# A change to a kernel

A Trainium2 kernel in raw Bass. Each change is traced through the code before it is run; then its result is given, and at the end why.

## The inputs

From the reference program:

~~~python
D_MODEL = 1024
BATCH = 1
SEQ = 256
DEPTH = 2
DEC_BATCH = 8
DEC_SEQ = 8
PAST_LEN = 2048
PAGE_SIZE = 128
POOL_GROUPS = 4
POOL_GROUP_DIM = 128
POOL_WIDTH = POOL_GROUPS * POOL_GROUP_DIM
POOL_WINDOWS = (2, 4, 8, 16)
POOL_BUF = max(POOL_WINDOWS) - 1
POOL_OUT_GROUP = D_MODEL // POOL_GROUPS
CONV_WIDTH = 512
CONV_KERNEL = 31
CONV_BUF = CONV_KERNEL - 1
DN_HEADS = 4
DN_DK = 128
DN_DV = 128
DN_QK = DN_HEADS * DN_DK
DN_V = DN_HEADS * DN_DV
QKV_WIDTH = 2 * DN_QK + DN_V
SHORT_KERNEL = 4
SHORT_BUF = SHORT_KERNEL - 1
CHUNK = 64
N_BRANCH = 3
POOL_OFF = 0
CONV_A_OFF = POOL_OFF + POOL_WIDTH
CONV_B_OFF = CONV_A_OFF + CONV_WIDTH
QKV_OFF = CONV_B_OFF + CONV_WIDTH
Z_OFF = QKV_OFF + QKV_WIDTH
DNA_OFF = Z_OFF + DN_V
DNB_OFF = DNA_OFF + DN_HEADS
GATE_OFF = DNB_OFF + DN_HEADS
IN_COLS = GATE_OFF + N_BRANCH * D_MODEL
D_FF = 2816
N_EXPERTS = 8
TOP_K = 2
D_FF_EXPERT = 1408
N_DENSE = (DEPTH + 1) // 2
N_MOE = DEPTH // 2
DEEPNORM_ALPHA = (2 * DEPTH) ** 0.25
~~~

The reference program's inputs, by name, type and shape:

~~~text
x_prompt: float32 [1, 256, 1024]
x_sample: float32 [8, 8, 1024]
state_pool: float32 [2, 8, 15, 512]
state_conv: float32 [2, 8, 30, 512]
state_qkv_conv: float32 [2, 8, 3, 1536]
state_delta: float32 [2, 8, 4, 128, 128]
w_in: float32 [2, 1024, 6664]
w_pool: float32 [2, 4, 128, 256]
pool_scale: float32 [2, 1024]
w_dw: float32 [2, 31, 512]
b_dw: float32 [2, 512]
conv_ln_g: float32 [2, 512]
conv_ln_b: float32 [2, 512]
w_conv_out: float32 [2, 512, 1024]
w_short: float32 [2, 4, 1536]
a_log: float32 [2, 4]
dt_bias: float32 [2, 4]
dn_norm_g: float32 [2, 128]
w_dn_out: float32 [2, 512, 1024]
w_out: float32 [2, 1024, 1024]
ln1_g: float32 [2, 1024]
ln1_b: float32 [2, 1024]
ffn_wg: float32 [1, 1024, 2816]
ffn_wu: float32 [1, 1024, 2816]
ffn_wd: float32 [1, 2816, 1024]
w_router: float32 [1, 1024, 8]
b_router: float32 [1, 8]
moe_wg: float32 [1, 8, 1024, 1408]
moe_wu: float32 [1, 8, 1024, 1408]
moe_wd: float32 [1, 8, 1408, 1024]
ln2_g: float32 [2, 1024]
ln2_b: float32 [2, 1024]
~~~

## The kernel

This version passes the check below. Parts that the changes do not touch are left out, as marked.

~~~python
import numpy as np
DEPTH, D, SEQ, NSEQ, TS = 2, 1024, 256, 8, 8
T = SEQ + NSEQ * TS
KT = D // 128
H = 4
CK, SK_, PB = 31, 4, 15
CB, SB = CK - 1, SK_ - 1
FT = 11
NE = 8
CAP = 128
ALPHA = (2 * DEPTH) ** 0.25
CHUNK = 64
# ... lines 13 to 16 left out
N_QKV, N_AB, N_POOL, N_Z, N_G, N_YP, N_YC, N_YD, N_WO = 12, 8, 4, 4, 24, 1, 4, 4, 8
# ... lines 18 to 21 left out
U_YP = U_G + N_G
U_YC = U_YP + N_YP
U_YD = U_YC + N_YC
U_WO = U_YD + N_YD
NU = U_WO + N_WO
NB = (NU + 1) // 2
NOUT = 6 + 1 + H
FU = 2 * FT + 8
# ... lines 30 to 33 left out
WIN = 72
# ... lines 35 to 51 left out
def build(nc, io):
# ... lines 53 to 58 left out
    with ctx:
# ... lines 60 to 90 left out
        WAB, WRT, BRT = 0, 8 * KT, 8 * KT + NE * KT
# ... lines 92 to 99 left out
        (qxp, qxs, qh, qT, kT, vT, Z, S, oT, tp, ts, TEMP) = lay(
            max(E1, E2), ("qxp", [128, 2, SB + SEQ], f32), ("qxs", [128, 2, NSEQ, SB + TS], f32),
            ("qh", [128, 12, NSEQ, SB], f32),
            ("qT", [128, H, T], f32), ("kT", [128, H, T], f32), ("vT", [128, H, T], f32), ("Z", [128, H, T], f32),
            ("S", [128, H, 128], f32), ("oT", [128, H, T], f32),
            ("tp", [128, 12, SB], f32), ("ts", [128, 12, NSEQ, SB], f32))
# ... lines 106 to 120 left out
        (fh, fl, Hl, ACC) = lay(max(E1, FH), ("fh", [128, 3, FUNIT], f32r), ("fl", [128, 3, FUNIT], f32r),
                                ("Hl", [128, FT, T], f32r))
        (acc, gbc, E6) = lay(ACC, ("acc", [128, KT, T], f32), ("gbc", [128, NE, T], f32))
# ... lines 124 to 133 left out
        (sqx, _) = lay(sum(size(s) for s in ([1, NCON], [1, DEPTH, NPAR], [1, KT, T])), ("sqx", [128, KT, T], f32))
# ... lines 135 to 144 left out
        PS = [ctx.enter_context(nc.psum_tensor(f"ps{i}", [128, 512], f32)) for i in range(8)]
        def sem(name):
            return ctx.enter_context(nc.semaphore(name))
# ... lines 148 to 150 left out
        def ones(rows=128, n=128):
            return C("ones", rows).broadcast_to([rows, n])
# ... lines 153 to 157 left out
        def P(l, name, i=0):
            o, _ = PAR[name]
            return par[:, l, o + i:o + i + 1]
# ... lines 161 to 167 left out
        w_hi, w_lo, unit_done = sem("w_hi"), sem("w_lo"), sem("unit_done")
        first_in, first_hi, first_lo = sem("first_in"), sem("first_hi"), sem("first_lo")
        evict_act, evict_dve = sem("evict_act"), sem("evict_dve")
        hist_zero, vch, ach = sem("hist_zero"), sem("vch"), sem("ach")
        qc_done, qt_done, qs_done, sqr_done = sem("qc_done"), sem("qt_done"), sem("qs_done"), sem("sqr_done")
        ssq_done, nrm_root, nrm_inv = sem("ssq_done"), sem("nrm_root"), sem("nrm_inv")
        tails_done = sem("tails_done")
# ... lines 175 to 180 stand in the diff
        split_hi, split_lo = sem("split_hi"), sem("split_lo")
        yp_done, mix_done = sem("yp_done"), sem("mix_done")
        dmm, d_act, d_dve = sem("dmm"), sem("d_act"), sem("d_dve")
        gb_made, dif_made, kdec_made, eg_made = sem("gb_made"), sem("dif_made"), sem("kdec_made"), sem("eg_made")
        arg_made, dec_made, x0_made, y0_made = sem("arg_made"), sem("dec_made"), sem("x0_made"), sem("y0_made")
        s_zero, rms_sq, rms_sum, rms_inv, o_made = sem("s_zero"), sem("rms_sq"), sem("rms_sum"), sem("rms_inv"), sem("o_made")
        vblk_made = sem("vblk_made")
        fraw_in = [sem(f"fraw_in{i}") for i in range(5)]
        f_hi, f_lo, f_done = sem("f_hi"), sem("f_lo"), sem("f_done")
# ... lines 190 to 228 left out
        FIRST = [sum(len(groups_of(v)) for v in range(u)) for u in range(NU)]
# ... lines 230 to 232 left out
        def bank_free(eng, l, g):
            n = l * len(GROUPS) + g - 4
            if n >= 0:
                eng.wait_ge(*evicted(*divmod(n, len(GROUPS))))
        def gbank(l, g):
            return PS[(l * len(GROUPS) + g) % 4]
# ... lines 239 to 269 left out
        SPL, NSPL = {"d": 0, "c": 4, "o": 8, "m": 12, "x1": 20, "x2": 28}, 36
        def split(l, name, i):
            return 8 + l * NSPL + SPL[name] + i + 1
        def x_split(l):
            return 8 if l == 0 else split(l - 1, "x2", 7)
# ... lines 275 to 284 stand in the diff
            return ln_at(l, w) - l - (w > 0)
        def conved(l, i):
            return tap_added, tap_at(l, i, CK - 1)
        def tap_at(l, i, k):
            return (4 * l + i) * CK + k + 1
# ... lines 290 to 335 left out
        CHAIN = [(t, n) for t, n, _ in PROD if n != "rs" and not (t == 2 and n[0] in "bs")]
        total, done = sum(weight(t, n) for t, n in CHAIN), 0.0
# ... lines 338 to 389 left out
        def _(sp):
            def load_block(l, b):
                n = l * NB + b
                if n >= 3:
                    m, c = divmod(n - 3, NB)
                    sp.wait_ge(w_lo, m * NU + min(2 * c + 2, NU))
# ... lines 396 to 406 left out
            def load_experts(l):
                lo, hi = e_range(l)
                with sp.Fori(lo, hi) as e:
                    for i in range(FU):
# ... lines 411 to 417 left out
                        src = w[:, o:o + k * n].rearrange("p (k n) -> p k n", n=n)[:, :, 128 * c:128 * c + 128]
# ... lines 419 to 549 left out
        def _(act):
            steps = [0]
            def link(ins):
                steps[0] += 1
                ins.then_inc(ach, 1)
                act.wait_ge(ach, steps[0])
            def head(n):
                if n >= DEPTH * NU:
                    return
                if n == 0:
                    act.wait_ge(first_in, 16)
                    for c, done in ((slice(0, UNIT // 2), first_hi), (slice(UNIT // 2, UNIT), w_hi)):
                        act.activation(Wh[:, 0, c], raw[:, 0, 0, c], ACT.Copy).then_inc(done, 1)
# ... lines 563 to 566 left out
                if n >= 3:
                    act.wait_ge(unit_done, n - 2)
                act.activation(Wh[:, n % 3, :], raw[:, b % 3, u % 2, :], ACT.Copy).then_inc(w_hi, 1)
            def unit(l, u):
                if u >= U_YP:
                    return
                act.wait_ge(unit_done, l * NU + u + 1)
                bank = gbank(l, FIRST[u])
# ... lines 575 to 590 left out
                elif u < U_POOL:
                    i = (u - U_AB) // 2
                    if (u - U_AB) % 2 == 0:
                        act.activation(cxp[:, i, CB:], pr, ACT.Copy, scale=0.5)
                        act.activation(cxs[:, i, :, CB:], sa, ACT.Copy, scale=0.5).then_inc(evict_act, 1)
                    else:
                        if i:
                            act.wait_ge(glu_done, l * 4 + i)
                        act.activation(std[:, :], bank[:, 0:T], ACT.Tanh, scale=0.5).then_inc(evict_act, 1)
# ... lines 600 to 602 left out
                elif u < U_G:
# ... lines 604 to 607 left out
                    act.activation(sq[:, i % 2, :], bank[:, 0:T], ACT.Tanh, scale=0.5).then_inc(evict_act, 1)
                else:
                    act.activation(G[:, u - U_G, :], bank[:, 0:T], ACT.Tanh, scale=0.5).then_inc(evict_act, 1)
# ... lines 611 to 624 left out
            def tap(l, i, k):
# ... lines 626 to 635 left out
                ins = act.activation(dst[:, SEQ:T].rearrange("p (b t) -> p b t", b=NSEQ), cxs[:, i, :, k:k + TS], f,
                                     scale=w, **kw)
                ins.then_inc(tap_made, 1)
            def qact(l, i):
# ... lines 640 to 643 left out
                act.activation(yb[:, i % 2, :], dst, ACT.Tanh, scale=0.5).then_inc(qt_done, 1)
                if i < 8:
# ... lines 646 to 648 left out
                    act.activation(sq[:, i % 2, :], dst, ACT.Square).then_inc(sqr_done, 1)
            def root(l):
                act.wait_ge(ssq_done, 8 * (l + 1))
                act.activation(std[:, :], PS[4][:, 0:T], ACT.Sqrt, bias=4e-6).then_inc(nrm_root, 1)
            def ab_part(l, stage):
                if stage == 0:
                    act.wait_ge(ab_made, l + 1)
                    act.activation(std2[0:WIN, T:], PS[6][0:WIN, SEQ:T], ACT.Copy)
                    act.activation(std2[0:WIN, 0:T], PS[6][0:WIN, 0:T], ACT.Copy).then_inc(ab_moved, 1)
                    return
                act.wait_ge(ab_done, l + 1)
                for t in range(3):
                    ins = act.activation(ab[:, t, :], PS[7][:, WIN * t:WIN * t + 8], ACT.Copy)
                ins.then_inc(ab_copied, 1)
                act.wait_ge(ab_dve, 2 * l + 1)
                link(act.activation(tmp3[:, 1, :, :], tmp3[:, 0, :, :], ACT.Abs))
                link(act.activation(tmp3[:, 1, :, :], tmp3[:, 1, :, :], ACT.Exp, scale=-1.0))
                act.activation(tmp3[:, 1, :, :], tmp3[:, 1, :, :], ACT.Ln, bias=1.0).then_inc(ab_act, 1)
                act.activation(tmp3[:, 2, 0, :], par[:, l, PAR["a_log"][0]:PAR["a_log"][0] + 4], ACT.Exp).then_inc(ab_act, 1)
                act.activation(sc[:, 1, :, :], ab[:, :, 4:8], ACT.Tanh, scale=0.5).then_inc(ab_act, 1)
            def ln(l, w):
                k, n0 = 8, ln_at(l, w)
                src = (None, X, acc)[w]
                if w == 2:
# ... lines 673 to 688 stand in the diff
                    mhead(0)
# ... lines 690 to 697 stand in the diff
                    for m in range(4):
                        act.wait_ge(ln_norm, ln_at(l, 0) + m + 1)
                        act.activation(cacc[:, m, :], cacc[:, m, :], ACT.Identity, scale=P(l, "cg", m), bias=P(l, "cb", m))\
                            .then_inc(caff_done, 1)
                if stage == 2:
                    for m in range(4):
                        act.wait_ge(caff_done, l * 4 + m + 1)
                        if m < 2:
                            act.activation(sq[:, m, :], cacc[:, m, :], ACT.Tanh, scale=0.5).then_inc(csig, 1)
                if stage == 3:
                    for m in (2, 3):
                        act.wait_ge(csilu, l * 4 + m - 1)
                        act.activation(sq[:, m % 2, :], cacc[:, m, :], ACT.Tanh, scale=0.5).then_inc(csig, 1)
            def dsplit(l, i):
                if i == 3:
                    act.wait_ge(unit_done, l * NU + U_YP)
                act.wait_ge(d_made, 8 * (l + 1) if i < 3 else l * 8 + 2 * i + 2)
                act.activation(dh[:, i, :] if i < 3 else Xh[:, 7, :], dif[:, i, :], ACT.Copy).then_inc(split_hi, 1)
            def csplit(l):
                act.wait_ge(unit_done, l * NU + U_YP)
                for m in range(4):
                    act.wait_ge(csilu, l * 4 + m + 1)
                    act.activation(Xh[:, m, :], cacc[:, m, :], ACT.Copy, scale=0.5).then_inc(split_hi, 1)
            def delta(l, t, name):
# ... lines 722 to 724 left out
                own = slice(0, nb)
# ... lines 726 to 728 left out
                if name == "cm":
                    act.wait_ge(z_done, 4 * (l + 1))
                    for m in (0, 1):
                        act.wait_ge(ln_cent, ln_at(l, 0) + m + 1)
                        act.activation(sq[:, m % 2, :], cacc[:, m, :], ACT.Square).then_inc(ln_sq, 1)
                elif name == "cv":
                    act.activation(std[:, :], b[:, 0:T], ACT.Sqrt, scale=1.0 / 512, bias=1e-5).then_inc(inc, 1)
                elif name == "rs":
                    act.activation(std[:, :], b[:, 0:T], ACT.Sqrt, scale=1.0 / 128, bias=1e-6).then_inc(inc, 1)
# ... lines 738 to 747 left out
                elif name == "NT":
                    act.activation(NT[:, own, :], b4, ACT.Copy).then_inc(inc, 1)
                    for m in (2, 3) if t == 2 else ():
                        act.wait_ge(ln_cent, ln_at(l, 0) + m + 1)
                        act.wait_ge(ln_sqs, sqs_at(l, 0) + m - 1)
                        act.activation(sq[:, m % 2, :], cacc[:, m, :], ACT.Square).then_inc(ln_sq, 1)
# ... lines 754 to 766 left out
                elif name == "o":
# ... lines 768 to 770 left out
                    for h in range(H):
                        if h >= 2:
                            act.wait_ge(rms_sum, l * 2 + h - 1)
                        act.activation(sq[:, h % 2, :], oT[:, h, :], ACT.Square).then_inc(rms_sq, 1)
            def exps(l, t):
# ... lines 776 to 779 left out
                act.activation(dec[:, own, :], dec[:, own, :], ACT.Exp, scale=-1.0).then_inc(dec_made, 1)
                act.activation(eg[:, own, :], b4, ACT.Exp).then_inc(consumed(j)[0], 1)
                act.activation(decT[:, own, :], decT[:, own, :], ACT.Exp).then_inc(eg_made, 1)
            def rms(l, h):
                act.wait_ge(o_made, l * 4 + h + 1)
                act.activation(Xh[:, 4 + h, :], oT[:, h, :], ACT.Copy).then_inc(split_hi, 1)
            def mix(l, m):
                act.wait_ge(mix_done, l * 8 + m + 1)
                act.activation(Mh[:, m, :], G[:, m, :], ACT.Copy).then_inc(split_hi, 1)
            def fhead(e, i):
                w = UNIT if i < 2 * FT else FUNIT
                act.wait_ge(fraw_in[i % 5], e * (FU // 5 * 16) + (i // 5 + 1) * 16)
                act.wait_ge(f_done, e * FU + (i + 1))
                act.activation(fh[:, i % 3, 0:w], fraw[:, i % 5, 0:w], ACT.Copy).then_inc(f_hi, 1)
            def ffn(l):
                lo, hi = e_range(l)
                def hhead(e, j):
                    if l == 0:
                        act.wait_ge(f_uev, e * FT + (2 + j + 1))
                    else:
                        act.wait_ge(f_h, (e - lo) * FT + (j + 1))
                    act.activation(Hh[:, j, :], hf[:, j % 2, :], ACT.Copy).then_inc(f_hhi, 1)
                def one(e):
                    for j in range(FT):
# ... lines 804 to 806 left out
                        act.wait_ge(f_done, e * FU + (3 + 2 * j + 1))
# ... lines 808 to 826 left out
            def gates_everywhere():
                for t in range(3):
                    for half in range(2):
                        act.wait_ge(gb_done, 2 * t + half + 1)
# ... lines 831 to 839 left out
            def experts():
# ... lines 841 to 844 left out
                for q in range(6):
                    half, t = divmod(q, 3)
# ... lines 847 to 852 left out
                for half in range(2):
                    act.wait_ge(x0_mm, half + 1)
                    act.activation(xf[:, 512 * half:512 * half + 512], PS[1 - half][:, :], ACT.Copy).then_inc(x0_moved, 1)
# ... lines 856 to 895 left out
            for m in range(KT):
                if m % 4 == 0:
                    act.wait_ge(xa_in if m < 4 else xb_in, 16)
                act.activation(Xh[:, m, :], X[:, m, :], ACT.Copy).then_inc(split_hi, 1)
                if m % 4 == 3:
                    head(m // 4)
            for l in range(DEPTH):
# ... lines 903 to 936 left out
                else:
                    router(l)
                    experts()
                    with act.If(overflow(act)):
                        act.wait_ge(m_acc, 4 * NE)
                        for m in range(KT):
                            act.activation(Xh[:, m, :], X[:, m, :], ACT.Copy).then_inc(split_hi, 1)
                        gates_everywhere()
                        ffn(l)
                ln(l, 2)
        @block.tensor
        def _(pe):
            def mm3(out, wh, wl, xh, xl, start, stop):
# ... lines 950 to 959 stand in the diff
                    pe.wait_ge(w_lo, n + 1)
                if u < U_YP or u >= U_WO:
                    xh, xl = (Xh, Xl) if u < U_YP else (Mh, Ml)
                    if p == 0:
                        bank_free(pe, l, g)
                    for k in (2 * p, 2 * p + 1):
                        if u == 0:
                            pe.wait_ge(split_lo, x_split(l) - KT + k + 1)
                        if u == U_WO:
                            pe.wait_ge(split_lo, split(l, "m", k))
                        c = slice(128 * k, 128 * k + 128)
                        ins = mm3(gbank(l, g)[:, 0:T], hi[:, c], lo[:, c], xh[:, k, :], xl[:, k, :], k == 0, k == KT - 1)
                elif u == U_YP:
                    for m in (2 * p, 2 * p + 1):
                        pe.wait_ge(split_lo, split(l, "d", m // 2))
                        bank_free(pe, l, g + m)
                        c = slice(128 * m, 128 * m + 128)
                        xh, xl = (dh[:, p, :], dl[:, p, :]) if p < 3 else (Xh[:, 7, :], Xl[:, 7, :])
                        mm3(gbank(l, g + m)[:, 0:T], hi[:, c], lo[:, c], xh, xl, True, True).then_inc(yp_seen, 1)
                    if p == 3:
                        pe.wait_ge(yp_seen, (l + 1) * 8)
                        pe.sem_inc(unit_done, 1)
                    return
                else:
                    k0 = 0 if u < U_YD else 4
                    m = p // 2
                    if p % 2 == 0:
                        bank_free(pe, l, g + m)
                    for k in (2 * (p % 2), 2 * (p % 2) + 1):
                        if m == 0 and u in (U_YC, U_YD):
                            pe.wait_ge(split_lo, split(l, "c" if u < U_YD else "o", k))
                        c = slice(512 * m + 128 * k, 512 * m + 128 * k + 128)
                        ins = mm3(gbank(l, g + m)[:, 0:T], hi[:, c], lo[:, c], Xh[:, k0 + k, :], Xl[:, k0 + k, :],
                                  k == 0, k == 3)
                if p == 3:
                    ins.then_inc(unit_done, 1)
            def ssq(l, i):
                if (l, i) == (0, 0):
                    pe.wait_ge(con_in, 48)
# ... lines 999 to 1004 stand in the diff
                    ins = pe.matmul(bank[0:WIN, 0:T], wsm[:, at + 8 * k:at + 8 * k + WIN], X[:, k, :], start=(k == 0),
                                    stop=(k == KT - 1))
                ins.then_inc(made, 1)
            def by_token(bank, done, twice):
                for t in range(3):
                    if t == 2 and twice:
                        ins = pe.transpose(bank[:, WIN * t:WIN * t + WIN], std2[0:WIN, 128 * t:128 * t + 128], C("ident", WIN)[:, 0:WIN])
                    else:
                        ins = pe.transpose(bank[0:rows(t), WIN * t:WIN * t + WIN], std[0:WIN, cols(t)],
                                           C("ident", WIN)[:, 0:WIN])
                ins.then_inc(done, 1)
            def ab_part(l, stage):
                if stage == 0:
                    pe.wait_ge(state_in, 48 * (l + 1))
                    eight(WAB, PS[6], shifts(l, 1) - KT if l else 0, ab_made)
# ... lines 1020 to 1022 left out
            def ln(l, w):
                k, n0 = 8, ln_at(l, w)
                if w == 1:
                    pe.wait_ge(*evicted(l, FIRST[U_WO + 6]))
                    pe.wait_ge(xsum, (l + 1) * (KT - 2))
                    last = X[:, KT - 1, :]
# ... lines 1029 to 1035 stand in the diff
                else:
# ... lines 1037 to 1044 stand in the diff
                if j % len(PROD) >= 4:
                    pe.wait_ge(*consumed(j - 4))
                b = dbank(j)
                p = "s" if t == 2 else "p"
                cum = C("cum_" + p)
                heads = range(blocks(t))
                def out4(h, n):
                    return b[:, n * h:n * h + n]
                if name == "cm":
                    for m in range(4):
                        pe.wait_ge(*conved(l, m))
                        ins = pe.matmul(b[:, 0:T], ones(), cacc[:, m, :], start=(m == 0), stop=(m == 3))
                elif name == "cv":
                    for m in range(4):
                        pe.wait_ge(ln_sq, ln_at(l, 0) + m + 1)
                        ins = pe.matmul(b[:, 0:T], ones(), sq[:, m % 2, :], start=(m == 0), stop=(m == 3))
# ... lines 1061 to 1068 left out
                elif name[0] == "n":
                    pe.wait_ge(nrm_inv, l + 1)
                    ins = pe.matmul(b[:, 0:T], spread(int(name[1])), rstd[:, :], start=True, stop=True)
# ... lines 1072 to 1087 left out
                elif name in ("kt", "vt"):
# ... lines 1089 to 1091 left out
                    src = kT if name == "kt" else vT
# ... lines 1093 to 1175 left out
                else:
                    h, half = int(name[1]), int(name[2])
# ... lines 1178 to 1183 left out
            def router(l):
                eight(WRT, PS[6], shifts(l, 2) - KT, rt_made)
                for q in range(6):
                    half, t = divmod(q, 3)
# ... lines 1188 to 1205 left out
            def experts():
# ... lines 1207 to 1293 left out
                for half in range(2):
                    pe.wait_ge(x0_moved, half + 1)
# ... lines 1296 to 1351 left out
            def ffn(l):
                lo, hi = e_range(l)
                with pe.Fori(lo, hi) as e:
                    for i in range(FU):
# ... lines 1356 to 1362 left out
                        else:
                            pe.wait_ge(f_dev, e * 8 + (8 + p - 2 * FT + 1))
                        if i == 1:
                            continue
                        n, xh, xl = (KT, Xh, Xl) if i < 2 * FT else (FT, Hh, Hl)
# ... lines 1368 to 1384 stand in the diff
                                pe.wait_ge(split_lo, split(l, "x1", k))
                            if i == 2 * FT:
                                pe.wait_ge(f_hlo, e * FT + (2 + k + 1))
                            c = slice(128 * k, 128 * k + 128)
                            ins = mm3(PS[i % 6][:, 0:T], fh[:, i % 3, c], fl[:, i % 3, c], xh[:, k, :], xl[:, k, :],
                                      k == 0, k == n - 1)
                        ins.then_inc(f_done, 1)
            pe.sem_inc(f_done, 3)
# ... lines 1393 to 1395 left out
            for l in range(DEPTH):
# ... lines 1397 to 1417 left out
        def _(dve):
# ... lines 1419 to 1423 left out
            def link(ins):
                dve.wait_ge(vch, step(ins))
            def seqs(ap):
                return ap.rearrange("p (b t) -> p b t", b=NSEQ)
            def qconv(l, i):
# ... lines 1429 to 1432 left out
                last = {}
                for k in range(SK_):
                    w = P(l, "w_short", SK_ * i + k)
                    for part in (0, 1):
                        src = qxp[:, s, k:k + SEQ] if part == 0 else qxs[:, s, :, k:k + TS]
                        out = dst[:, at_head(h, 0, SEQ)] if part == 0 else seqs(dst[:, at_head(h, SEQ, T - SEQ)])
                        if k:
                            dve.wait_ge(vch, last[part])
# ... lines 1441 to 1447 left out
                dve.wait_ge(vch, last[0])
# ... lines 1449 to 1454 left out
            def glu(l, i):
# ... lines 1456 to 1458 left out
                dve.scalar_tensor_tensor(out=cxs[:, i, :, CB:], in0=seqs(std[:, SEQ:T]), scalar=1.0,
                                         in1=cxs[:, i, :, CB:], op0=ALU.add, op1=ALU.mult).then_inc(glu_done, 1)
            def z_silu(l, i):
                dve.wait_ge(*evicted(l, U_Z + i))
                dve.scalar_tensor_tensor(out=Z[:, i, :], in0=sq[:, i % 2, :], scalar=1.0, in1=Z[:, i, :],
                                         op0=ALU.add, op1=ALU.mult).then_inc(z_done, 1)
            def ab_part(l):
                a = PAR["dt"][0]
                dve.wait_ge(ab_copied, l + 1)
                dve.tensor_tensor(tmp3[:, 0, :, :], ab[:, :, 0:4], over(par[:, l, a:a + 4], 3), ALU.add).then_inc(ab_dve, 1)
# ... lines 1469 to 1478 left out
            def root(l):
                dve.wait_ge(nrm_root, l + 1)
                dve.reciprocal(rstd[:, :], std[:, :]).then_inc(nrm_inv, 1)
            summed = [0]
            def pool(l, i, part, s):
                w, n = WINDOWS[i], PB + (SEQ if part == 0 else TS)
                d, levels = dif[:, i, :], WINDOWS[i].bit_length() - 1
                src = pxp[:, i, :] if part == 0 else pxs[:, i, :, :]
                def at(ap, a, b):
# ... lines 1488 to 1497 left out
                if s < levels:
                    lo, cur = 2 ** (s + 1) - 1, bufs[(s - 1) % 2] if s else src
                    ins = dve.tensor_tensor(at(bufs[s % 2], lo, n), at(cur, lo, n), at(cur, lo - 2 ** s, n - 2 ** s), ALU.add)
                elif s == levels:
                    out = d[:, 0:SEQ] if part == 0 else seqs(d[:, SEQ:T])
                    ins = dve.scalar_tensor_tensor(out=out, in0=at(whole_sum, PB, n), scalar=1.0 / w, in1=at(src, PB, n),
                                                   op0=ALU.mult, op1=ALU.subtract)
# ... lines 1505 to 1507 left out
                else:
                    ins = dve.tensor_tensor(d[:, 0:16], spare, src[:, PB:PB + 16], ALU.subtract)
# ... lines 1510 to 1512 left out
                    summed[0] = step(ins)
            def frest(e, i):
                w = UNIT if i < 2 * FT else FUNIT
                dve.wait_ge(f_hi, e * FU + (i + 1))
                dve.tensor_tensor(fl[:, i % 3, 0:w], fraw[:, i % 5, 0:w],
# ... lines 1518 to 1572 stand in the diff
            def cnorm(l, stage):
                n0 = ln_at(l, 0)
                if stage == 0:
                    dve.wait_ge(*read(l, 2, "cv"))
                    dve.wait_ge(ln_cent, n0 + 4)
                    link(dve.reciprocal(rstd[:, :], std[:, :]))
                    for m in range(4):
                        dve.tensor_tensor(cacc[:, m, :], cacc[:, m, :], rstd[:, :], ALU.mult).then_inc(ln_norm, 1)
                if stage == 3:
                    for m in range(4):
                        dve.wait_ge(csig, l * 4 + m + 1)
                        dve.scalar_tensor_tensor(out=cacc[:, m, :], in0=sq[:, m % 2, :], scalar=1.0, in1=cacc[:, m, :],
                                                 op0=ALU.add, op1=ALU.mult).then_inc(csilu, 1)
            def dsplit(l, i):
                dve.wait_ge(split_hi, split(l, "d", i))
                lo, hi = (dl[:, i, :], dh[:, i, :]) if i < 3 else (Xl[:, 7, :], Xh[:, 7, :])
                dve.tensor_tensor(lo, dif[:, i, :], hi.bitcast(f32), ALU.subtract).then_inc(split_lo, 1)
            def csplit(l):
                for m in range(4):
                    dve.wait_ge(split_hi, split(l, "c", m))
                    dve.scalar_tensor_tensor(out=Xl[:, m, :], in0=cacc[:, m, :], scalar=0.5,
                                             in1=Xh[:, m, :].bitcast(f32), op0=ALU.mult, op1=ALU.subtract)\
                        .then_inc(split_lo, 1)
# ... lines 1596 to 1600 left out
            def delta(l, t, name):
# ... lines 1602 to 1620 left out
                elif name == "rs":
                    dve.wait_ge(*read(l, t, "rs"))
                    dve.reciprocal(rstd[:, :], std[:, :]).then_inc(rms_inv, 1)
# ... lines 1624 to 1628 left out
                elif name == "cm":
                    for m in range(4):
# ... lines 1631 to 1633 left out
                        if m < 3:
                            ins.then_inc(ln_cent, 1)
                    link(ins)
                    dve.sem_inc(ln_cent, 1)
                    dve.sem_inc(inc, 1)
                elif name == "gc":
                    dve.wait_ge(*read(l, t, "gc"))
                    dve.tensor_tensor(scal(7), scal(4), scal(3), ALU.subtract).then_inc(dif_made, 1)
# ... lines 1642 to 1681 left out
                elif name[0] in "xy":
# ... lines 1683 to 1688 left out
                    dve.tensor_tensor(m[:, own, :], m[:, own, :], b4, ALU.add).then_inc(inc, 1)
                elif name in ("p0", "p1"):
                    q = slice(64 * int(name[1]), 64 * int(name[1]) + 64)
                    dve.wait_ge(*read(l, t, "u"))
                    dve.tensor_tensor(vn[q, :, :], uu[q, :, :], b4[q], ALU.subtract).then_inc(inc, 1)
# ... lines 1694 to 1702 left out
                elif name == "p":
# ... lines 1704 to 1706 left out
                    at = [a.rearrange("p h (i n) -> p h i n", i=NSEQ) for a in (by_head(uf), oT[:, :, cols(t)])]
# ... lines 1708 to 1714 left out
                elif name[0] == "s":
                    h, half = int(name[1]), int(name[2])
# ... lines 1717 to 1732 left out
            def wrest(n):
                if n >= DEPTH * NU:
                    return
                if n == 0:
                    for c, made, done in ((slice(0, UNIT // 2), first_hi, first_lo), (slice(UNIT // 2, UNIT), w_hi, w_lo)):
                        dve.wait_ge(made, 1)
                        dve.tensor_tensor(Wl[:, 0, c], raw[:, 0, 0, c], Wh[:, 0, c].bitcast(f32), ALU.subtract).then_inc(done, 1)
                    return
                l, u = divmod(n, NU)
                b = l * NB + u // 2
                dve.wait_ge(w_hi, n + 1)
                dve.tensor_tensor(Wl[:, n % 3, :], raw[:, b % 3, u % 2, :],
                                  Wh[:, n % 3, :].bitcast(f32), ALU.subtract).then_inc(w_lo, 1)
# ... lines 1746 to 1784 left out
            def ffn(l):
                lo, hi = e_range(l)
                def rest(e, j):
                    dve.wait_ge(f_hhi, e * FT + (j + 1))
                    dve.tensor_tensor(Hl[:, j, :], hf[:, j % 2, :], Hh[:, j, :].bitcast(f32), ALU.subtract).then_inc(f_hlo, 1)
# ... lines 1790 to 1868 left out
            def experts(l):
# ... lines 1870 to 1894 left out
                def add(pair, m):
# ... lines 1896 to 2046 left out
    put("before", np.tile((np.arange(NE)[None, :] < np.arange(NE)[:, None]).astype(np.float32).ravel(), (128, 1)))
# ... lines 2048 to 2087 left out
                        ("ln2_g", _tiles(a["ln2_g"][l])), ("ln2_b", _tiles(a["ln2_b"][l])),
# ... lines 2089 to 2124 left out
~~~

## The check

Each version is built for the chip and then run in the instruction-level simulator with its race detector on. The run must end, and the outputs must be finite and agree with the reference within bounds. A version can fail by a data race, a semaphore race, a deadlock, NaN or inf, wrong values, a read of memory that it has not written, or a refusal by the build. The simulator fills memory that was never written with NaN and refuses most reads of bytes that still belong to an earlier tile.

## Change 1, to the kernel above

~~~diff
--- before.py
+++ after.py
@@ -175,6 +175,8 @@
         ab_done, ab_copied, ab_act, ab_dve = sem("ab_done"), sem("ab_copied"), sem("ab_act"), sem("ab_dve")
         glu_done, tap_made, tap_added, z_done, d_made = sem("glu_done"), sem("tap_made"), sem("tap_added"), sem("z_done"), sem("d_made")
         ln_sum, ln_cent, ln_sq, ln_sqs = sem("ln_sum"), sem("ln_cent"), sem("ln_sq"), sem("ln_sqs")
+        a_cent, a_sq, a_sqs, a_std = sem("a_cent"), sem("a_sq"), sem("a_sqs"), sem("a_std")
+        a_norm, a_aff, a_hi, a_lo = sem("a_norm"), sem("a_aff"), sem("a_hi"), sem("a_lo")
         ln_std, ln_norm, aff_done, caff_done = sem("ln_std"), sem("ln_norm"), sem("aff_done"), sem("caff_done")
         yp_seen = sem("yp_seen")
         csig, csilu = sem("csig"), sem("csilu")
@@ -275,10 +277,13 @@
         LNT = [4, 8, 8]
         def ln_at(l, w):
             return l * sum(LNT) + sum(LNT[:w])
+        HALF_A, HALF_B = slice(0, T // 2), slice(T // 2, T)
+        def a_at(l, w):
+            return 8 * (2 * l + w - 1)
         def shifts(l, w):
             return 16 * l + 8 * (w - 1)
         def ln_banks(l, w):
-            return (gbank(l, FIRST[U_WO + 5]), gbank(l, FIRST[U_WO + 6])) if w == 1 else (PS[6], PS[7])
+            return [gbank(l, FIRST[U_WO + i]) for i in (5, 6, 4)] if w == 1 else [PS[6], PS[7], PS[5]]
         def router_next(l, w):
             return (l, w) == (DEPTH - 1, 1)
         def sqs_at(l, w):
@@ -673,16 +678,26 @@
                     head((l + 1) * NU)
                     head((l + 1) * NU + 1)
                 act.activation(warm[:, :], C("ones", 1), ACT.Sqrt)
+                a0, eps = a_at(l, w), 4e-5 if w == 1 else 1e-5
+                squares, squares_a = ln_banks(l, w)[1:]
                 for m in range(k):
+                    act.wait_ge(a_cent, a0 + m + 1)
+                    act.activation(sqx[:, m, HALF_A], src[:, m, HALF_A], ACT.Square).then_inc(a_sq, 1)
+                for m in range(k):
+                    if m == 2:
+                        act.wait_ge(a_sqs, a0 + k)
+                        act.activation(std[:, HALF_A], squares_a[:, HALF_A], ACT.Sqrt, scale=1.0 / (128 * k), bias=eps).then_inc(a_std, 1)
                     act.wait_ge(ln_cent, n0 + m + 1)
-                    act.activation(sqx[:, m, :], src[:, m, :], ACT.Square).then_inc(ln_sq, 1)
+                    act.activation(sqx[:, m, HALF_B], src[:, m, HALF_B], ACT.Square).then_inc(ln_sq, 1)
                 act.wait_ge(ln_sqs, sqs_at(l, w) + k)
-                act.activation(std[:, :], ln_banks(l, w)[1][:, 0:T], ACT.Sqrt, scale=1.0 / (128 * k),
-                               bias=(4e-5 if w == 1 else 1e-5)).then_inc(ln_std, 1)
+                act.activation(std[:, HALF_B], squares[:, HALF_B], ACT.Sqrt, scale=1.0 / (128 * k), bias=eps).then_inc(ln_std, 1)
                 if (l, w) == (DEPTH - 1, 2):
                     for m in range(k):
+                        act.wait_ge(a_norm, a0 + m + 1)
+                        act.activation(X[:, m, HALF_A], X[:, m, HALF_A], ACT.Identity, bias=P(l, "ln2_b", m))
+                    for m in range(k):
                         act.wait_ge(ln_norm, n0 + m + 1)
-                        act.activation(X[:, m, :], X[:, m, :], ACT.Identity, bias=P(l, "ln2_b", m)).then_inc(aff_done, 1)
+                        act.activation(X[:, m, HALF_B], X[:, m, HALF_B], ACT.Identity, bias=P(l, "ln2_b", m)).then_inc(aff_done, 1)
                     return
                 if w == 1 and l:
                     act.wait_ge(out_done, (l + 1) * NOUT * 16)
@@ -690,8 +705,12 @@
                     mhead(1)
                     return
                 for m in range(k):
+                    act.wait_ge(a_norm, a0 + m + 1)
+                    act.activation(Xh[:, m, HALF_A], X[:, m, HALF_A], ACT.Identity, bias=P(l, ("ln1_b", "ln2_b")[w - 1], m))\
+                        .then_inc(a_hi, 1)
+                for m in range(k):
                     act.wait_ge(ln_norm, n0 + m + 1)
-                    act.activation(Xh[:, m, :], X[:, m, :], ACT.Identity, bias=P(l, ("ln1_b", "ln2_b")[w - 1], m))\
+                    act.activation(Xh[:, m, HALF_B], X[:, m, HALF_B], ACT.Identity, bias=P(l, ("ln1_b", "ln2_b")[w - 1], m))\
                         .then_inc(split_hi, 1)
             def cnorm(l, stage):
                 if stage == 1:
@@ -950,10 +969,33 @@
                 pe.matmul(out, wl, xh, start=start, stop=False)
                 pe.matmul(out, wh, xl, start=False, stop=False)
                 return pe.matmul(out, wh, xh, start=False, stop=stop)
+            def half(l, u, k0, cut):
+                n = l * NU + u
+                for k in (k0, k0 + 1):
+                    if cut == HALF_A:
+                        pe.wait_ge(a_lo, a_at(l - 1, 2) + k + 1)
+                    else:
+                        pe.wait_ge(split_lo, x_split(l) - KT + k + 1)
+                    c = slice(128 * k, 128 * k + 128)
+                    ins = mm3(gbank(l, FIRST[u])[:, cut], Wh[:, n % 3, c], Wl[:, n % 3, c], Xh[:, k, cut], Xl[:, k, cut],
+                              k == 0, k == KT - 1)
+                return ins
             def part(l, u, p):
                 n = l * NU + u
                 g = FIRST[u]
                 hi, lo = Wh[:, n % 3, :], Wl[:, n % 3, :]
+                if l and u < 2:
+                    if p == 0:
+                        pe.wait_ge(w_lo, n + 1)
+                        bank_free(pe, l, g)
+                    half(l, u, 2 * p, HALF_A)
+                    if (u, p) == (1, 3):
+                        for k0 in range(0, KT, 2):
+                            for v in range(2):
+                                ins = half(l, v, k0, HALF_B)
+                                if k0 == KT - 2:
+                                    ins.then_inc(unit_done, 1)
+                    return
                 if n == 0 and p == 0:
                     pe.wait_ge(first_lo, 1)
                 elif p == (0 if n else 2):
@@ -999,6 +1041,17 @@
                 pe.wait_ge(sqr_done, l * 8 + i + 1)
                 pe.matmul(PS[4][:, 0:T], picked(i), sq[:, i % 2, :], start=(i == 0), stop=(i == 7)).then_inc(ssq_done, 1)
             def eight(at, bank, x_ready, made):
+                if at != WAB:
+                    for k in range(KT):
+                        pe.wait_ge(a_aff, k + 1)
+                        pe.matmul(bank[0:WIN, HALF_A], wsm[:, at + 8 * k:at + 8 * k + WIN], X[:, k, HALF_A], start=(k == 0),
+                                  stop=(k == KT - 1))
+                    for k in range(KT):
+                        pe.wait_ge(aff_done, x_ready + k + 1)
+                        ins = pe.matmul(bank[0:WIN, HALF_B], wsm[:, at + 8 * k:at + 8 * k + WIN], X[:, k, HALF_B], start=(k == 0),
+                                        stop=(k == KT - 1))
+                    ins.then_inc(made, 1)
+                    return
                 for k in range(KT):
                     if x_ready:
                         pe.wait_ge(aff_done, x_ready + k + 1)
@@ -1029,7 +1082,7 @@
                 else:
                     pe.wait_ge(acc_summed, l + 1)
                     last = acc[:, KT - 1, :]
-                total, squares = ln_banks(l, w)
+                total, squares, squares_a = ln_banks(l, w)
                 pe.matmul(total[:, 0:T], ones(), rstd[:, :], start=True, stop=False)
                 if w == 1:
                     pe.wait_ge(*evicted(l, FIRST[U_WO + 7]))
@@ -1037,8 +1090,12 @@
                     pe.wait_ge(acc_ready, l + 1)
                 pe.matmul(total[:, 0:T], ones(), last, start=False, stop=True).then_inc(ln_sum, 1)
                 for m in range(k):
+                    pe.wait_ge(a_sq, a_at(l, w) + m + 1)
+                    pe.matmul(squares_a[:, HALF_A], ones(), sqx[:, m, HALF_A], start=(m == 0), stop=(m == k - 1))\
+                        .then_inc(a_sqs, 1)
+                for m in range(k):
                     pe.wait_ge(ln_sq, n0 + m + 1)
-                    pe.matmul(squares[:, 0:T], ones(), sqx[:, m, :], start=(m == 0), stop=(m == k - 1))\
+                    pe.matmul(squares[:, HALF_B], ones(), sqx[:, m, HALF_B], start=(m == 0), stop=(m == k - 1))\
                         .then_inc(ln_sqs, 1)
             def delta(l, t, name):
                 j = number(l, t, name)
@@ -1368,17 +1425,21 @@
                         pe.wait_ge(f_lo, e * FU + (5 + i + 1))
                         if i == 0:
                             pe.wait_ge(f_dev, e * 8 + 4)
-                            for k0 in range(0, KT, 2):
-                                for j in range(2):
-                                    if k0 == 0 and j:
-                                        pe.wait_ge(f_lo, e * FU + (5 + 2))
-                                    for k in (k0, k0 + 1):
-                                        pe.wait_ge(split_lo, split(l, "x1", k))
-                                        c = slice(128 * k, 128 * k + 128)
-                                        ins = mm3(PS[j][:, 0:T], fh[:, j, c], fl[:, j, c], xh[:, k, :], xl[:, k, :],
-                                                  k == 0, k == KT - 1)
-                                    if k0 == KT - 2:
-                                        ins.then_inc(f_done, 1)
+                            for cut in (HALF_A, HALF_B):
+                                for k0 in range(0, KT, 2):
+                                    for j in range(2):
+                                        if k0 == 0 and j:
+                                            pe.wait_ge(f_lo, e * FU + (5 + 2))
+                                        for k in (k0, k0 + 1):
+                                            if l == 0 and cut == HALF_A:
+                                                pe.wait_ge(a_lo, a_at(l, 1) + k + 1)
+                                            else:
+                                                pe.wait_ge(split_lo, split(l, "x1", k))
+                                            c = slice(128 * k, 128 * k + 128)
+                                            ins = mm3(PS[j][:, cut], fh[:, j, c], fl[:, j, c], xh[:, k, cut], xl[:, k, cut],
+                                                      k == 0, k == KT - 1)
+                                        if k0 == KT - 2 and cut == HALF_B:
+                                            ins.then_inc(f_done, 1)
                             continue
                         for k in range(n):
                             if i == 0:
@@ -1518,55 +1579,71 @@
                                   fh[:, i % 3, 0:w].bitcast(f32), ALU.subtract).then_inc(f_lo, 1)
             def ln(l, w):
                 k, n0 = 8, ln_at(l, w)
-                src = (None, X, acc)[w]
+                src, a0 = (None, X, acc)[w], a_at(l, w)
+                if w == 2:
+                    wrest((l + 1) * NU)
                 dve.wait_ge(ln_sum, 2 * l + w)
                 total = ln_banks(l, w)[0]
+                def centred(m, cut):
+                    return dve.scalar_tensor_tensor(out=src[:, m, cut], in0=total[:, cut], scalar=-1.0 / (128 * k),
+                                                    in1=src[:, m, cut], op0=ALU.mult, op1=ALU.add)
                 for m in range(k):
                     if w == 1:
                         dve.wait_ge(*evicted(l, FIRST[U_WO + m]))
                     else:
                         dve.wait_ge(acc_ready, l + 1)
-                    dve.scalar_tensor_tensor(out=src[:, m, :], in0=total[:, 0:T], scalar=-1.0 / (128 * k), in1=src[:, m, :],
-                                             op0=ALU.mult, op1=ALU.add).then_inc(ln_cent, 1)
+                    centred(m, HALF_A).then_inc(a_cent, 1)
+                for m in range(k):
+                    centred(m, HALF_B).then_inc(ln_cent, 1)
                 if (l, w) == (0, 1):
                     dve.wait_ge(out_done, (l + 1) * NOUT * 16)
                     frest(0, 1)
                 if w == 2:
-                    wrest((l + 1) * NU)
                     wrest((l + 1) * NU + 1)
+                gain, bias = ("ln1_g", "ln1_b") if w == 1 else ("ln2_g", "ln2_b")
+                last, routed = (l, w) == (DEPTH - 1, 2), router_next(l, w)
+                def scaled(m, cut, norm):
+                    dve.scalar_tensor_tensor(out=X[:, m, cut], in0=src[:, m, cut], scalar=P(l, gain, m), in1=rstd[:, cut],
+                                             op0=ALU.mult, op1=ALU.mult).then_inc(norm, 1)
+                def shifted(m, cut, norm, n, aff):
+                    dve.wait_ge(norm, n + m + 1)
+                    dve.tensor_scalar(X[:, m, cut], X[:, m, cut], P(l, bias, m), None, ALU.add).then_inc(aff, 1)
+                def rest(m, cut, hi, n, lo):
+                    dve.wait_ge(hi, n)
+                    dve.scalar_tensor_tensor(out=Xl[:, m, cut], in0=X[:, m, cut], scalar=P(l, bias, m),
+                                             in1=Xh[:, m, cut].bitcast(f32), op0=ALU.add, op1=ALU.subtract).then_inc(lo, 1)
+                dve.wait_ge(a_std, 2 * l + w)
+                dve.wait_ge(a_cent, a0 + k)
+                link(dve.reciprocal(rstd[:, HALF_A], std[:, HALF_A]))
+                for m in range(k):
+                    scaled(m, HALF_A, a_norm)
+                    if m and routed:
+                        shifted(m - 1, HALF_A, a_norm, a0, a_aff)
+                    elif m and not last:
+                        rest(m - 1, HALF_A, a_hi, a0 + m, a_lo)
+                if routed:
+                    shifted(k - 1, HALF_A, a_norm, a0, a_aff)
+                elif not last:
+                    rest(k - 1, HALF_A, a_hi, a0 + k, a_lo)
                 dve.wait_ge(ln_std, 2 * l + w)
                 dve.wait_ge(ln_cent, n0 + k)
-                link(dve.reciprocal(rstd[:, :], std[:, :]))
-                gain, bias = ("ln1_g", "ln1_b") if w == 1 else ("ln2_g", "ln2_b")
-                def scaled(m):
-                    dve.scalar_tensor_tensor(out=X[:, m, :], in0=src[:, m, :], scalar=P(l, gain, m), in1=rstd[:, :],
-                                             op0=ALU.mult, op1=ALU.mult).then_inc(ln_norm, 1)
-                def shifted(m):
-                    dve.wait_ge(ln_norm, n0 + m + 1)
-                    dve.tensor_scalar(X[:, m, :], X[:, m, :], P(l, bias, m), None, ALU.add).then_inc(aff_done, 1)
-                def rest(m):
-                    dve.wait_ge(split_hi, split(l, "x1" if w == 1 else "x2", m))
-                    dve.scalar_tensor_tensor(out=Xl[:, m, :], in0=X[:, m, :], scalar=P(l, bias, m),
-                                             in1=Xh[:, m, :].bitcast(f32), op0=ALU.add, op1=ALU.subtract).then_inc(split_lo, 1)
-                if (l, w) == (DEPTH - 1, 2):
-                    for m in range(k):
-                        scaled(m)
-                elif router_next(l, w):
-                    scaled(0)
-                    for m in range(1, k):
-                        scaled(m)
-                        shifted(m - 1)
-                    shifted(k - 1)
-                else:
-                    scaled(0)
-                    for m in range(1, k):
-                        scaled(m)
-                        rest(m - 1)
-                    rest(k - 1)
+                link(dve.reciprocal(rstd[:, HALF_B], std[:, HALF_B]))
+                name = "x1" if w == 1 else "x2"
+                for m in range(k):
+                    scaled(m, HALF_B, ln_norm)
+                    if m and routed:
+                        shifted(m - 1, HALF_B, ln_norm, n0, aff_done)
+                    elif m and not last:
+                        rest(m - 1, HALF_B, split_hi, split(l, name, m - 1), split_lo)
+                if routed:
+                    shifted(k - 1, HALF_B, ln_norm, n0, aff_done)
+                elif not last:
+                    rest(k - 1, HALF_B, split_hi, split(l, name, k - 1), split_lo)
                     if w == 1:
                         frest(e_range(l)[0], 2)
+                    dve.wait_ge(split_lo, split(l, name, k - 1))
                     for m in range(k):
-                        shifted(m)
+                        shifted(m, slice(0, T), ln_norm, n0, aff_done)
             def acc_start(l):
                 dve.wait_ge(aff_done, shifts(l, 2))
                 dve.tensor_scalar(acc[:, :, :], X[:, :, :], ALPHA, None, ALU.mult).then_inc(acc_init, 1)
~~~

### Trace

1. Hunks in order, with T = 256 + 64 = 320, so HALF_A is columns 0:160 and HALF_B is 160:320.
   - Eight new semaphores, `a_cent` to `a_lo`.
   - `a_at(l, w)`; `ln_banks` returns a third bank.
   - ACT `ln`: squares, root, last bias and `Xh` copy, each in halves.
   - PE `half`, and `part` for layer 1 units 0 and 1.
   - PE `eight` for the router in halves.
   - PE `ln`: squares of A go to a separate bank.
   - PE `ffn`, i == 0: a loop over cuts on PS[0] and PS[1].
   - DVE `ln`: all in halves; `wrest((l + 1) * NU)` moves to the front; a `split_lo` wait precedes the full-width shift.

2. Counts. `a_at` gives 0, 8, 16, 24 for (0,1), (0,2), (1,1), (1,2). `a_cent`, `a_sq`, `a_sqs` and `a_norm` rise by 8 in each of the four norms, so the bases fit. `a_std` rises once each, and `2 * l + w` is 1, 2, 3, 4. Are `a_hi` and `a_lo` raised in every norm? No: ACT returns for (1,1) after `mhead(1)` and for (1,2) earlier. DVE waits on `a_hi` only in the `not last` branch after `routed`, so only with bases 0 and 8. `half` waits `a_at(0, 2) + k + 1`, 9 to 16, and `ffn` waits 1 to 8 only for l == 0. `a_aff` rises only in (1,1), and `pe.wait_ge(a_aff, k + 1)` runs only in the router. These agree.

3. Old counts. `aff_done` still rises 8 per norm: the full-width `shifted` for (0,1) and (0,2), the B half for (1,1), ACT's B half for (1,2). The router's `x_ready` is `shifts(1, 2) - 8` = 16, which matches. `split_hi` and `split_lo` rise once per tile with B. `unit_done` rises twice at the end of unit 1, for v = 0 and v = 1 at k0 = 6.

4. Banks for w = 1. Groups per unit: 52 units before U_YP give one each, YP gives 8, YC and YD two per unit (16 in all), so FIRST[U_WO] = 76 and a layer has 84 groups, a multiple of 4. Then U_WO+4, +5, +6 sit in PS[0], PS[1], PS[2]: total PS[1], squares PS[2], squares_a PS[0]. Is PS[0] evicted before PE writes it? PE waits `evicted(l, FIRST[U_WO + 7])` before the last total matmul. ACT's `unit` returns for `u >= U_YP`, so these evictions are not ACT's, and +7 follows +4 on DVE. The squares also follow `a_sq`, hence `ln_sum`. It closes.

5. Banks for w = 2: total PS[6], squares PS[7], squares_a PS[5]. Unit 29 of the FFN wrote PS[29 % 6] = PS[5]. PE waits `acc_ready` before finishing the total, and the squares come after `a_sq`, which follows `ln_sum`. The later writer of PS[5] on PE comes after PE's `a_lo` waits in `half`, and `a_lo` follows `a_std`, raised by ACT's read of PS[5].

6. Accumulation flags. By the Trainium skill's PSUM page, a first matmul clears the written bits of the whole bank on the quadrants it touches, without clearing data, so two groups open in one bank on the same quadrants, each with its own first matmul, would break. In `eight`, all eight A matmuls precede the first B one. In `ffn`, `cut` is the outer loop, so PS[0] A reaches k = 7 before PS[0] B starts. In `part`, unit 0 runs p = 0..3 on A, unit 1 likewise, then B. The A data stay and nothing adds to them again. In `ln`, A and B are in different banks, so ACT's read of `squares_a` at m == 2 does not meet PE's B writes. No group is open beside another.

7. ACT and DVE ordering as a cycle? DVE writes all 8 A and 8 B centrings before waiting `a_std`. ACT squares 8 A tiles, then B tiles 0 and 1, then waits `a_sqs` = a0 + 8, which PE supplies from `a_sq` alone. ACT then finishes B and its root, and only then raises `a_hi`. DVE's `rest(0, HALF_A, a_hi, a0 + 1, a_lo)` waits for that; ACT needs only `ln_cent` and `ln_sqs`, already produced or coming from PE, and for each `a_hi` the `a_norm` of the same tile, which DVE's `scaled` raises before that tile's `rest`. No cycle.

8. The moved `wrest(69)`. It waits `w_hi` >= 70 from `head(69)`, which ACT issues as the first act of its `ln` for w == 2, needing `unit_done` 67 and the raw block. Neither needs DVE's `ln`. For l = 1, n = 138 makes both return. Slot 69 % 3 = 0 was last read by unit 66, covered by `unit_done`. The layout lines placing `Wl` are left out, so its neighbours in memory during the FFN tail are unseen.

9. Can the delayed unit 69 stall anything? Unit 70's part waits `w_lo` 71, given by `wrest(70)` inside DVE's `ln`. Unit 72's head waits `unit_done` 70, after both units, but PE does not need it earlier. PE's main loop is left out, so whatever stands between units 0 and 1 there is unseen; `eight(WAB, ...)` would wait `aff_done`, which DVE raises without further PE help.

10. In-place X. For w = 1, `scaled` overwrites X A after `a_std`, hence after all A squares were read by ACT, and after `a_cent` a0 + 8. B waits `ln_std` and `ln_cent` n0 + 8. The full `shifted` waits only `ln_norm`, so is A's scaling ordered before it on DVE? `rest` waited `a_hi`, and ACT raised that after `a_norm`, so A's scaling is complete and ACT has read it. B's readers are covered by `split_hi`. The final `split_lo` wait covers DVE's own reads.

11. PS[1] between DVE and PE. PE's A matmul into PS[1] in `ffn` follows `a_lo` >= 2. Could `centred(7, HALF_B)`, reading PS[1], still run? ACT's `a_std` requires only `ln_cent` n0 + 2. But `a_hi` 1 is issued after ACT's B loop waited `ln_cent` n0 + 8, and `a_lo` 1 follows `a_hi` 1. The read is complete by a semaphore chain. The same chain passes ACT's wait on all `ln_sqs`, so PS[2] and `sqx` are read out before any `Xh` A write.

12. `rstd` and `std`. The total matmul reads `rstd`, and DVE waited `ln_sum` before any reciprocal. Each reciprocal is linked. The A and B columns are disjoint, so reciprocal B does not disturb `scaled` A.

13. The router and the output. X A is read after `a_aff`, B after `aff_done`; the later `acc_start` only reads X. For (1,2) the A bias on ACT has no increment of its own; `aff_done` rises on the later B activation of the same queue. The Trainium skill calls the ScalarE queue strict FIFO with increments on completion, so A's write is finished when B's increment fires.

14. Operands. 160 fp32 columns start at byte 640 of a bank, inside 2 KiB and 4-byte aligned. DVE's `centred` takes one PSUM input, as permitted. GpSimd is not involved. Eight semaphores are added; the total cannot be formed from the printed lines.

15. Forecast: every printed chain closes. The riskiest new access is PE's early A write into PS[0] and PS[1] in the dense FFN, closed by `pe.wait_ge(a_lo, a_at(l, 1) + k + 1)` through `a_hi` and ACT's earlier waits. The residue is the unseen PE main loop and the memory around `Wl`. A pass is expected.

Verdict before the run: it passes the check (chance of passing: 83 in 100).

### Result

The version passed the check. It also gave the right result on a Trainium2 chip.

## Why change 1 passed

A near version failed with a data race:

~~~text
RaceCondition: Single-core race (core 0)
WRITE(X_51) without proper synchronization with prior op READ(X_51) which is DVE instruction #522, but this WRITE is only synchronized with DVE instructions through #521.
[cut]
~~~

From that version to this one:

~~~diff
--- before.py
+++ after.py
@@ -1642,4 +1642,5 @@
                     if w == 1:
                         frest(e_range(l)[0], 2)
+                    dve.wait_ge(split_lo, split(l, name, k - 1))
                     for m in range(k):
                         shifted(m, slice(0, T), ln_norm, n0, aff_done)
~~~

The line that the near version lacks stands at the end of DVE `ln`. There `shifted(m, slice(0, T), ln_norm, n0, aff_done)` overwrites each X tile in place, while `rest(m, HALF_B, ...)` has just read half of it on the same engine. The wait in `shifted` is on `ln_norm`, which counts the `scaled` writes. The last DVE instructions of the B half are `scaled(7)`, `rest(6)`, `rest(7)`, followed for `w == 1` by one `frest`, so `ln_norm` and the `split_hi` chain cover nothing past `scaled(7)`.

The line `dve.wait_ge(split_lo, split(l, name, k - 1))` waits for the increment that `rest(7)` carries.

The near version differs only in that line. Its message says a WRITE of X is synchronized through DVE #521 but not with the read #522. Likely these are `scaled(7)` and `rest(6)`, and the write is `shifted(6)`; the message names no source line.

The rule comes from the message: the checker can want a wait even between two accesses of one engine. The older kernel had the same order without that wait and passed. Its read and write both used `X[:, m, :]`, where the change reads a half and writes the whole. That this match protected it is likely, not shown. Whether the near version would go wrong on a chip is not run.

The trace in hindsight. The forecast was right. Step 10 decided it: "The final `split_lo` wait covers DVE's own reads" names the line whose absence fails in the near version, though step 15 ranked the PE write into PS[0] and PS[1] as riskier. One detail of step 9 is inexact: `unit_done` 70 comes with the last matmul of v = 0, before the last pair of v = 1, so not after both units; nothing turns on it. Steps 8 and 9 left the memory around `Wl` and the PE main loop open, and step 14 left the semaphore total open; the pass settles these for the simulator and the build, and the correct chip result was given separately. Step 4 rested on the left-out definition of `evicted` for the order of the evictions of units +4 and +7.

To carry over. When a read is split into halves but a later in-place write on the same VectorE queue stays full-width, check that a wait covers the last reads and not only the writes that came before them.
